# A change to a kernel

A Trainium2 kernel in raw Bass. Each change is traced through the code before it is run; then its result is given, and at the end why.

## The inputs

From the reference program:

~~~python
D_MODEL = 1024
BATCH = 1
SEQ = 256
DEPTH = 2
N_A_LAYERS = DEPTH // 2
N_B_LAYERS = DEPTH - N_A_LAYERS
RMS_EPS = 1e-6
RET_HEADS = 4
RET_QK_DIM = D_MODEL // RET_HEADS
RET_V_DIM = 2 * D_MODEL // RET_HEADS
RET_CHUNK = 128
RET_IN = 2 * RET_HEADS * RET_QK_DIM + 2 * RET_HEADS * RET_V_DIM
FFN_HIDDEN = ((8 * D_MODEL + 3 * 256 - 1) // (3 * 256)) * 256
NSA_HEADS = 16
NSA_GROUPS = 4
NSA_REP = NSA_HEADS // NSA_GROUPS
NSA_HEAD_DIM = 64
CMP_LEN = 32
CMP_STRIDE = 16
CMP_HIDDEN = 256
SEL_LEN = 64
SEL_TOPK = 16
WINDOW = 512
Q_BLOCK = 128
NSA_IN = NSA_HEADS * NSA_HEAD_DIM + 3 * NSA_HEADS
KV_SHARED_OUT = 6 * NSA_GROUPS * NSA_HEAD_DIM
REL_BUCKETS = 32
REL_MAX_DIST = 128
DEPTH_2 = 1
CTX_LEN = 256
GRID_W = 64
EPS = 1e-6
CHUNK = 128
A_GROUPS = 8
A_WIDTH = 1024
A_GROUP_DIM = A_WIDTH // A_GROUPS
N_HEADS = 16
N_KV_HEADS = 4
HEAD_DIM = 64
B_WIDTH = N_HEADS * HEAD_DIM
KV_WIDTH = N_KV_HEADS * HEAD_DIM
WINDOW_2 = 128
BLOCK = 128
ROPE_BASE = 10000.0
OFF_U = 0
def setup_inputs(seed=0):
    out = dict(first_inputs(seed))
    for name, value in second_inputs(seed + 1).items():
        if name != "x":
            out[name + "_2"] = value
    return out
def setup_inputs(seed=0):
    import zlib
    import numpy as np
    out = dict(_drawn_inputs(seed))
    spreads = {}
    factors = {'ctx_2': 8.0,
     'c_ctx_2': 8.0,
     'b_ada_2': 8.0,
     'norm1_g_2': 8.0,
     'b_merge_gate_2': 8.0,
     'gmlp_ln_g_2': 8.0,
     'gmlp_ln_b_2': 8.0,
     'b_spatial_2': 8.0,
     'attn_sink_2': 8.0,
     'w_proj_b_2': 5.398,
     'norm2_g_2': 8.0,
     'w_router_2': 3.566,
     'w_exp_gate_2': 3.777,
     'w_exp_up_2': 3.515,
     'w_exp_down_2': 3.51}
    for name, (base, spread) in spreads.items():
        noise = np.random.default_rng([zlib.crc32(name.encode()), seed]).standard_normal(out[name].shape)
        drawn = base * np.exp(spread * noise) if base else spread * noise
        out[name] = __import__('jax').numpy.asarray(drawn.astype(out[name].dtype))
    for name, factor in factors.items():
        out[name] = (out[name] * factor).astype(out[name].dtype)
    return out
~~~

## The kernel

This version passes the check below. Parts that the changes do not touch are left out, as marked.

~~~python
from contextlib import ExitStack
import numpy as np
import concourse.bass as bass
from concourse import mybir
F32 = mybir.dt.float32
F32R = mybir.dt.float32r
ALU = mybir.AluOpType
ACT = mybir.ActivationFunctionType
AX_X = mybir.AxisListType.X
P = 128
D = 1024
T = 256
DC = D // P
# ... lines 14 to 16 left out
RET_V = 2 * D // RET_HEADS
HID = ((8 * D + 3 * 256 - 1) // (3 * 256)) * 256
PAIRS = HID // 256
HEADS = 16
GROUPS = 4
HD = 64
CMP_LEN, CMP_STRIDE = 32, 16
N_CMP = (T - CMP_LEN) // CMP_STRIDE + 1
BUCKETS, MAX_DIST = 32, 128
NEG = -1e30
LEAST = 1e20
TINY = float(np.finfo(np.float32).tiny)
A_GROUPS = 8
EXPERTS = 16
CAP = 2 * T // EXPERTS
DE = 2048
WINDOW = 128
GRID_W = 64
IN2 = 5632
# ... lines 36 to 44 stand in the diff
U_F0 = U_RO + 8
U_KV = U_F0 + 3 * PAIRS
# ... lines 47 to 52 left out
U_PA = U_IN2 + IN2 // 256
U_PB = U_PA + 4
U_WO = U_PB + 4
U_END = U_WO + 4
# ... lines 57 to 86 left out
TOLD = {N_POST0: 0, N_POSTF0: 3, N_POST1: 6, N_POSTF1: 9, U_PB: 12, U_WO: 15}
SUM_BANK = {N_PRE0: 4, N_POST0: 0, N_PREF0: 4, N_POSTF0: 0, N_PRE1: 4, N_POST1: 4, N_PREF1: 0, N_POSTF1: 4,
# ... lines 89 to 95 stand in the diff
R_MASKT = R_MASK + 1
IN2_ORDER = [4, 5, 6, 7, 12, 13, 0, 1, 2, 3, 8, 9, 10, 11] + list(range(14, 22))
def program(nc, a, out):
    ctx = ExitStack()
    with ctx:
        def sb(name, shape, dtype=F32):
# ... lines 102 to 126 stand in the diff
        ones = sb("ones", [P, P])
        cs = sb("cond_silu", [P, DC, 32])
        root = sb("root", [P, T])
        rs = sb("inv_root", [P, T])
        mod = sb("mod", [P, 2, 48])
        gain = sb("mod_gain", [P, 3, DC])
        rs_tok = sb("inv_root_by_token", [P, 4])
        early = ring_tail[:, UNIT + 1024:2 * UNIT]
        w_gate = early[:, 0:384].rearrange("p (k n) -> p k n", k=DC)
        w2k = early[:, 384:640].rearrange("p (c r d) -> p c r d", c=2, r=2)
        vc = early[:, 640:896].rearrange("p (b n) -> p b n", b=2)
        kc = early[:, 896:1024].rearrange("p (g r n) -> p g r n", g=GROUPS, r=2)
# ... lines 139 to 144 stand in the diff
        table_of = sb("table_of", [P, 1])
        st = sb("softmax_stats", [P, 4, 32])
        ARENA = 62 * 256
        arena = sb("arena", [P, ARENA])
        ps = ctx.enter_context(nc.psum_tensor("ps", [P, 8, 512], F32))
        gate_dram = nc.dram_tensor("gate_turned", (D,), F32).ap()
        bias_dram = nc.dram_tensor("bias_skew", (HEADS, P, 384), F32).ap()
        def at(kb, *dims):
            n = int(np.prod(dims))
            o = int(kb * 256)
            assert o + n <= ARENA, (kb, dims)
            v = arena[:, o:o + n]
            if len(dims) == 1:
                return v
            names = "abcd"[:len(dims)]
            return v.rearrange(f"p ({' '.join(names)}) -> p {' '.join(names)}", **dict(zip(names, dims)))
# ... lines 161 to 163 left out
        def tab(name):
            o, n = TABS[name]
            return tabs[:, o:o + n]
        ident = tab("ident")
        spare = xn.rearrange("p k t -> p (k t)")
        q_r = at(0, RET_HEADS, 2, T)
# ... lines 170 to 178 stand in the diff
        sT = at(48, 2, 384)
        gs = [at(52, 512), at(54, 512)] + [xn[:, i:i + 2, :].rearrange("p a t -> p (a t)") for i in (2, 4)]
# ... lines 181 to 216 left out
        ya = at(32, DC, T)
        q_w = at(40, DC, T)
# ... lines 219 to 226 stand in the diff
        gate_rows = smalls[0:DC, P:2 * P]
# ... lines 228 to 249 stand in the diff
        lo_ready = sem("weights_lo_ready")
        xhi_ready = sem("tokens_hi_ready")
# ... lines 252 to 258 stand in the diff
        half_landed = sem("half_of_first_landed")
# ... lines 260 to 263 left out
        decay_in = sem("decay_in")
# ... lines 265 to 270 stand in the diff
        sq_ready = sem("sq_ready")
# ... lines 272 to 347 left out
        q_rot = sem("q_rot")
# ... lines 349 to 352 left out
        pab_ev = sem("pab_ev")
# ... lines 354 to 361 stand in the diff
        part_mm = sem("part_mm")
# ... lines 363 to 372 left out
        pick_set = sem("pick_set")
        xe_mm = sem("xe_mm")
        xe_ev = sem("xe_ev")
        cur_set = sem("cur_set")
# ... lines 377 to 383 left out
        moe_mm = sem("moe_mm")
# ... lines 385 to 392 left out
        def slot8(U):
            return ring[U % RING].rearrange("p (k n) -> p k n", k=8)
        def slot4(U):
            return ring[U % RING].rearrange("p (k n) -> p k n", k=4)
        def half_src(w, n0, half):
# ... lines 398 to 415 stand in the diff
        @block.sync
        def _(sp):
            def load(U, src, k, round_=0):
                dst = {8: slot8, 4: slot4, 2: slot2}[k](U) if k else ring[U % RING]
                V = U - RING
                if V in WHOLE:
                    sp.wait_ge(used, V + 1 + round_ * 6)
                elif V >= 0:
                    sp.wait_ge(lo_ready, 2 * SPLIT_NO[V] + 2 + round_ * 12)
                sp.dma_start(dst, src).then_inc(landed[U % RING], 16)
# ... lines 426 to 428 left out
            first = col_src(w_in, 256 * order[0])
            for half in range(2):
# ... lines 431 to 447 stand in the diff
                    sp.wait_ge(ss_ready, 1)
                elif n == 8:
                    sp.wait_ge(xhi_ready, X_RO + 8)
                    sp.wait_ge(xlo_ready, X_RO + 8)
                if n % 8 >= 2:
                    sp.wait_ge(ada_add, n - 1)
                r = ADA_BLOCKS[b]
                sp.dma_start(ada_slots[2 * b + n % 2],
                             ada_v[:, k, UNIT * r:UNIT * r + UNIT]).then_inc(ada_landed[n % 2], 16)
# ... lines 457 to 508 left out
            for U0, w in ((U_PA, "w_proj_a_2"), (U_PB, "w_proj_b_2"), (U_WO, "w_out_2")):
                for u in range(4):
# ... lines 511 to 542 stand in the diff
            sp.wait_ge(out_done, 32)
        def taken(eng, U, r=0):
            eng.wait_ge(used, r * 6 + (U + 1) if not isinstance(r, int) else U + 1)
        def split_hi(act, U, r=0):
            n = SPLIT_NO[U]
            act.wait_ge(landed[U % RING], r * (96 // RING) + 16 * (U // RING + 1))
            if n >= 2:
                taken(act, SPLIT_UNITS[n - 2], r)
            for q in range(2):
                c = slice(q * UNIT // 2, (q + 1) * UNIT // 2)
                act.activation(w_hi[:, n % 2, c], ring[U % RING][:, c], ACT.Copy).then_inc(hi_ready, 1)
        def split_lo(dve, U, r=0):
            n = SPLIT_NO[U]
            for q in range(2):
                c = slice(q * UNIT // 2, (q + 1) * UNIT // 2)
                dve.wait_ge(hi_ready, r * 12 + (2 * n + q + 1))
                dve.tensor_tensor(w_lo[:, n % 2, c], ring[U % RING][:, c], w_hi[:, n % 2, c],
                                  ALU.subtract).then_inc(lo_ready, 1)
        JOINTS = {N_POST0: U_F0 + 1, N_POSTF0: U_KV + 1, N_POST1: U_F1 + 1}
        def quarter_hi_split(act, U, i):
            c = slice(i * UNIT // 4, (i + 1) * UNIT // 4)
            act.activation(w_hi[:, SPLIT_NO[U] % 2, c], ring[U % RING][:, c],
                           ACT.Copy).then_inc((quarter_hi, hi_ready)[i % 2], 1)
# ... lines 566 to 583 left out
        def split_tokens_hi(act, src, ready):
            for k in range(DC):
                act.wait_ge(xn_ready, ready + k + 1)
                act.activation(x_hi[:, k, :], src[:, k, :], ACT.Copy).then_inc(xhi_ready, 1)
        def token_lo(dve, x0, src, k):
            dve.wait_ge(xhi_ready, x0 + k + 1)
            dve.tensor_tensor(x_lo[:, k, :], src[:, k, :], x_hi[:, k, :], ALU.subtract).then_inc(xlo_ready, 1)
# ... lines 591 to 611 left out
        @block.tensor
# ... lines 613 to 621 stand in the diff
                        pe.wait_ge(sq_added, 2 * n + 2)
# ... lines 623 to 633 left out
            def col_products(U, bank, place, r=0, x0=None):
# ... lines 635 to 646 left out
                mm.then_inc(used, 1)
# ... lines 648 to 651 left out
            def pair_products(U, banks, place, x0, n):
                def chunk(v, k):
# ... lines 654 to 656 left out
                    for b in range(2):
                        for i, (w, x) in enumerate(((hi, x_hi), (hi, x_lo), (lo, x_hi))):
                            left, right = place(b, w[:, k, :], x[:, k, :])
                            mm = pe.matmul(ps[:, banks[v], b * T:b * T + T], left, right,
                                           start=k == 0 and i == 0 and b == 0, stop=k == 7 and i == 2,
                                           skip_group_check=True)
# ... lines 663 to 677 left out
            def wide_tok(U, banks, half, x0=None):
# ... lines 679 to 689 left out
                mm.then_inc(used, 1)
            def row_T(U, x, banks, first, last, r=0, free=None):
# ... lines 692 to 694 left out
                for b in range(8):
                    if free and b % 2 == 0 and free[b // 2]:
                        pe.wait_ge(*free[b // 2])
# ... lines 698 to 704 left out
                mm.then_inc(used, 1)
            def row_pair(U0, u, n, x0, banks, free=None):
                pe.wait_ge(xlo_ready, x0 + u + 1)
                row_T(U0 + u, [two_chunks(v, u % 4) for v in (x_hi, x_lo)], banks, u == 0, u == n - 1,
                      free=free if u == 0 else None)
# ... lines 710 to 720 stand in the diff
            hi, lo = parts_of(U_RET)
            for k in range(8):
# ... lines 723 to 725 left out
                for b in range(2):
                    for i, (w, x) in enumerate(((hi, x_hi), (hi, x_lo), (lo, x_hi))):
                        mm = pe.matmul(ps[:, 5, b * T:b * T + T], w[:, k, b::2], x[:, k, :],
                                       start=k == 0 and i == 0 and b == 0, stop=k == 7 and i == 2,
                                       skip_group_check=True)
            mm.then_inc(used, 1)
            norm(N_PRE0)
            col_products(U_RET + 1, 7, lambda b, w, x: (w[:, b::2], x))
            pe.wait_ge(first_in, FIRST_IN)
            def ada(k):
# ... lines 736 to 742 left out
                mm.then_inc(used, 1)
# ... lines 744 to 781 left out
            for hd in range(RET_HEADS):
# ... lines 783 to 787 left out
                for e in range(4):
                    o = ps[:, 2 + e // 2, (e % 2) * T:(e % 2) * T + T]
                    c0 = hd * RET_V + e * P
                    pe.matmul(o, v_r[:, 0, c0:c0 + P], sT[:, hd % 2, 0:T], start=e % 2 == 0, stop=False,
                              skip_group_check=True)
                    mm = pe.matmul(o[:, P:T], v_r[:, 1, c0:c0 + P], sT[:, hd % 2, T:T + P], start=False, stop=True,
                                   skip_group_check=True)
# ... lines 795 to 803 left out
                for e in range(2):
                    mm = pe.matmul(ps[:, 4, 0:T], ones[:], sq[:, e, :], start=e == 0, stop=e == 1)
                mm.then_inc(oss, 1)
            for u in range(8):
                row_pair(U_RO, u, 8, X_RO, ACC[N_POST0], ((g_sc, 7), None, (g_sc, 8), (oroot, 4)))
# ... lines 809 to 815 stand in the diff
                    if j >= 2:
# ... lines 817 to 841 left out
                row_T(U0 + 32, [two_chunks(v, 0) for v in (x_hi, x_lo)], acc, False, True)
# ... lines 843 to 849 stand in the diff
                    pe.wait_ge(kv_ev, u - 1)
# ... lines 851 to 857 left out
            pe.wait_ge(rest_in, REST_IN)
# ... lines 859 to 867 left out
            for w in range(2):
                for kind in range(2):
                    take(U_W1 + 2 * w + kind)
                for c in range(8):
                    for kind in range(2):
# ... lines 873 to 875 left out
                        if c == 7:
                            mm.then_inc(used, 1)
# ... lines 878 to 951 left out
            def n_values(p):
# ... lines 953 to 961 left out
                for br in range(2):
                    for odd, o, d, g in outs:
                        pe.matmul(o, v_n[:, br, 0, d], n_pT[(2 * p + odd) % 4][:, br, 0:T], start=br == 0, stop=False,
                                  skip_group_check=True)
                    for odd, o, d, g in outs:
                        pe.matmul(o[:, P:T], v_n[:, br, 1, d], n_pT[(2 * p + odd) % 4][:, br, T:T + P], start=False, stop=False,
                                  skip_group_check=True)
                rows = slice(32 * (p % 4), 32 * (p % 4) + 32)
                pe.matmul(ps[:, 6, 0:T], vc[rows, p // 4, :], n_pc[rows, p // 4, :], start=False, stop=True,
                          skip_group_check=True).then_inc(s_pv, 2)
# ... lines 972 to 1147 left out
            def lg_partial(ks):
                for k in ks:
                    pe.wait_ge(x2_done, k // 2 + 1)
                    j = 32 * (k % 4)
                    mm = pe.matmul(ps[j:j + 32, 5, 0:T], wr_gained[:, k, :], h[:, k, :], start=k < 4, stop=k >= 4,
                                   skip_group_check=True)
                return mm
            def ss_partial(ks):
                for k in ks:
                    pe.wait_ge(sq_ready, 4 * N_MOE + k // 2 + 1)
                    j = 32 * (k % 4)
                    mm = pe.matmul(ps[j:j + 32, 4, 0:T], ones[:, 0:32], sq[:, k, :], start=k < 4, stop=k >= 4,
                                   skip_group_check=True)
                return mm
            def turn_tokens(b):
# ... lines 1163 to 1167 left out
                mm.then_inc(tok_mm, 1)
# ... lines 1169 to 1186 left out
            pe.wait_ge(r_seq, R_AFF)
# ... lines 1188 to 1194 stand in the diff
                                  ident[0:EXPERTS, 0:EXPERTS])
            mm.then_inc(r_tr, 1)
            pe.wait_ge(r_seq, R_MASKT)
            m = [e_small[:, 1, t * EXPERTS:(t + 1) * EXPERTS] for t in range(2)]
            pe.matmul(ps[:, 4, 0:2 * EXPERTS], tab("tri"), e_small[:, 1, 0:2 * EXPERTS], start=True, stop=False,
# ... lines 1200 to 1206 stand in the diff
                    pe.wait_ge(pick_set, 2)
                if j >= 6:
# ... lines 1209 to 1218 stand in the diff
                for t in range(2):
                    for half in range(2):
                        pp = slice(64 * half, 64 * half + 64)
# ... lines 1222 to 1225 left out
                if n < EXPERTS:
                    mm.then_inc(moe_mm, 1)
            def expert(e):
# ... lines 1229 to 1235 stand in the diff
                    if part and not first:
                        moe(e)
                        pe.wait_ge(e_hset, e)
                    for q in range(4):
                        w = 4 * part + q
# ... lines 1241 to 1247 stand in the diff
                                mm = pe.matmul(ps[32 * j:32 * j + 32, bank, :], xe(k)[:, e * CAP:(e + 1) * CAP],
                                               sl[:, c, 512 * j:512 * j + 512], start=k == 0, stop=k == 7)
                        mm.then_inc(e_used, 1)
                        if first and w in GATHERS:
# ... lines 1252 to 1264 left out
                for m in range(4):
                    mm = pe.transpose(ps[:, 7, m * P:m * P + P], e_hid[:, m::4], ident)
                mm.then_inc(eh_tr, 1)
                pe.wait_ge(eh_ev, e + 1)
# ... lines 1269 to 1278 stand in the diff
                            mm = pe.matmul(ps[32 * g:32 * g + 32, 6, :],
                                           e_hidT[:, m * P + 32 * (w - 8):m * P + 32 * (w - 8) + 32],
                                           sl[:, m, 512 * half:512 * half + 512],
# ... lines 1282 to 1298 stand in the diff
                    if ready:
# ... lines 1300 to 1309 left out
            def tokens_hi(posted, name):
                for k in range(DC):
                    act.wait_ge(h_ready, POST[posted] + k + 1)
                    act.activation(x_hi[:, k, :], h[:, k, :], ACT.Copy, scale=col(name, k)).then_inc(xhi_ready, 1)
# ... lines 1314 to 1320 left out
            for half in range(2):
                act.wait_ge(x_in[half], 16)
                for k in range(4 * half, 4 * half + 4):
                    act.activation(x_hi[:, k, :], h[:, k, :], ACT.Copy, scale=col("mix_pre0", k)).then_inc(xhi_ready, 1)
                act.wait_ge((half_landed, landed[0])[half], 16)
                c = slice(half * UNIT // 2, (half + 1) * UNIT // 2)
                act.activation(w_hi[:, 0, c], ring[0][:, c], ACT.Copy).then_inc(hi_ready, 1)
# ... lines 1328 to 1342 left out
            for u in range(8):
                taken(act, U_RET + 8 + u)
                if u % 2:
                    for t in range(2):
                        act.activation(v_r[:, t, 512 * (u // 2):512 * (u // 2) + 512],
                                       ps[:, ((2, 3), (5, 7))[u // 2 % 2][t], :], ACT.Copy,
                                       scale=rs_tok[:, t:t + 1]).then_inc(v_ev, 1)
# ... lines 1350 to 1361 left out
            def o_root(hd):
                act.wait_ge(oss, hd + 1)
                act.activation(root[:], ps[:, 4, 0:T], ACT.Sqrt, scale=1.0 / RET_V, bias=EPS).then_inc(oroot, 1)
# ... lines 1365 to 1372 left out
                    ada_rows_out(0, 6)
# ... lines 1374 to 1380 stand in the diff
            pair_hi(act, 0, two_chunks(o_r, 0))
# ... lines 1382 to 1391 left out
            def post(n, last, U):
                act.activation(table_of[:], ones[:, 0:1], ACT.Sqrt)
                split_hi(act, U)
                if n in JOINTS:
                    act.wait_ge(landed[(U + 1) % RING], 16 * ((U + 1) // RING + 1))
# ... lines 1397 to 1483 left out
            def v_out(u):
                taken(act, U_KV + 4 + u)
                for t in range(2):
                    ins = act.activation(v_n[:, u, t, :], ps[:, 5 + 2 * u, t * T:t * T + T], ACT.Copy,
                                         scale=rs_tok[:, 2 + t:3 + t])
# ... lines 1489 to 1507 left out
            def q_out(u):
                taken(act, U_NQ + u)
                act.activation(q_n[:, 2 * u:2 * u + 2, :],
                               ps[:, 5 if u == 0 else 7, :].rearrange("p (c t) -> p c t", c=2), ACT.Copy,
                               scale=HD ** -0.5).then_inc(nq_ev, 1)
# ... lines 1513 to 1678 left out
            act.activation(ss_part, ps[:, 4, 0:T], ACT.Copy).then_inc(ssp_ev, 1)
            act.wait_ge(fold_mm, 1)
            act.activation(st[:, 1, 0:2], ps[:, 7, 0:4:2], ACT.Sqrt, scale=1.0 / D, bias=EPS).then_inc(moe_root, 1)
# ... lines 1682 to 1686 left out
            ins.then_inc(r_exp, 1)
# ... lines 1688 to 1695 stand in the diff
                if not first:
                    act.wait_ge(e_hset, e)
                act.activation(e_silu, ps[:, 4, :], ACT.Silu).then_inc(e_act, 1)
                act.wait_ge(ep_tr, e + 1)
                if not first:
                    act.wait_ge(moe_mm, e)
                act.activation(e_pT, ps[:, 7, 0:T], ACT.Copy).then_inc(ep_ev, 1)
# ... lines 1703 to 1705 left out
            act.wait_ge(eh_tr, EXPERTS)
# ... lines 1707 to 1714 left out
        def _(dve):
# ... lines 1716 to 1720 left out
            dve.memset(ones[:], 1.0).then_inc(constants_set, 1)
# ... lines 1722 to 2288 left out
            def gathered(j):
                part, k, src = xe_place(j)
                i = 8 * (k % 2) + k // 2
                dve.wait_ge(xe_mm, j - j % 2 + 2)
# ... lines 2293 to 2299 left out
            dve.tensor_tensor(by_slot(wpick), by_slot(pick), aff.unsqueeze(3).to_broadcast([P, 2, EXPERTS, CAP]),
# ... lines 2301 to 2307 stand in the diff
                dve.wait_ge(e_used, e * E_UNITS + 8)
                if not first:
                    dve.wait_ge(eh_tr, e)
                dve.tensor_tensor(e_hid, e_silu, ps[:, 5, :], ALU.mult).then_inc(e_hset, 1)
                dve.wait_ge(eh_tr, e + 1)
                if not first:
# ... lines 2314 to 2321 stand in the diff
            dve.wait_ge(rest_in, REST_IN + 16)
            for t in range(2):
                dve.wait_ge(fin_root, 2 * t + 2)
                finished(dve.reciprocal(st[:, 1, 12 + t:13 + t], st[:, 1, 10 + t:11 + t]))
                dve.scalar_tensor_tensor(out=o_tok[:, t, :].rearrange("p (b n) -> p b n", b=2),
                                         in0=ps[:, 2 * t:2 * t + 2, :], scalar=st[:, 1, 12 + t:13 + t],
                                         in1=final_gain[:].rearrange("p (b n) -> p b n", b=2), op0=ALU.mult,
# ... lines 2329 to 2334 stand in the diff
            for u in range(8):
                pool.wait_ge(qk_rot, u + 1)
                dst = (q_r if u % 2 == 0 else k_r)[:, u // 2, :, :].rearrange("p c t -> p (c t)")
                pool.tensor_tensor(dst, rot[:, u % 2, 0, :], rot[:, u % 2, 1, :], ALU.add).then_inc(qk_done, 1)
# ... lines 2339 to 2344 left out
            for dst, src in rests:
                pool.dma_start(dst, src).then_inc(rest_in, 16)
            pool.wait_ge(brow_ev, 1)
            pool.dma_start(bias_dram, bias_rows.unsqueeze(1).to_broadcast([HEADS, P, 384])).then_inc(turned_out, 16)
# ... lines 2349 to 2357 left out
            pool.dma_start(gate_dram.rearrange("(c p) -> c p", p=P), gate_rows).then_inc(turned_out, 16)
# ... lines 2359 to 2368 left out
            for hd in range(HEADS):
                S = w_s[hd % 4]
# ... lines 2371 to 2385 stand in the diff
                if e:
# ... lines 2387 to 2393 stand in the diff
def rotary_tables():
    f = np.float32
# ... lines 2396 to 2418 left out
    return np.concatenate([parts[n].astype(f) for n in TABS], axis=1)
def decay_table():
    log_gamma = np.log(1.0 - 2.0 ** (-5.0 - np.arange(RET_HEADS)))
    rel = np.arange(T)[None, :] - np.arange(P)[:, None]
    one = [np.where(rel >= 0, np.exp(np.maximum(rel, 0) * g), 0.0) * RET_QK ** -0.5 for g in log_gamma]
    return np.concatenate([np.concatenate([m, m[:, :P]], axis=1) for m in one], axis=1).astype(np.float32)
def bucket_table(dist):
    f = np.float32
    half = BUCKETS // 2
    n = np.maximum(dist, 0)
    nf = np.maximum(n, 1).astype(f)
    large = half + (np.log(nf / f(half)) / f(np.log(MAX_DIST / half)) * f(BUCKETS - half)).astype(np.int32)
    bucket = np.where(n < half, n, np.minimum(large, BUCKETS - 1))
    bucket = np.where(dist >= 0, bucket, BUCKETS)
    return (np.arange(BUCKETS + 1)[:, None] == bucket.reshape(1, -1)).astype(f)
def kernel(**inputs):
# ... lines 2435 to 2437 left out
    def by_chunk(v):
# ... lines 2439 to 2451 stand in the diff
             "mix_post1": x["mix_norm_post"][1], "ffn_pre0": x["ffn_norm_pre"][0], "ffn_pre1": x["ffn_norm_pre"][1],
             "ffn_post0": x["ffn_norm_post"][0], "ffn_post1": x["ffn_norm_post"][1], "kv_norm": x["kv_norm"],
# ... lines 2454 to 2456 left out
    for odd, n in enumerate(("first_of_pair", "second_of_pair")):
        small[n] = ((row // CMP_W % 2 == odd) & (row % CMP_W < N_CMP)).astype(np.float32)
    columns = [by_chunk(small[n]) if n in small else pairs(x["cmp_" + n]) for n in COLS]
    tok = np.arange(P)[None, :]
    cmp_dist = np.concatenate([(P * t + tok - (CMP_STRIDE * n + CMP_LEN - 1)) for t in range(2) for n in range(N_CMP)])
# ... lines 2462 to 2468 stand in the diff
        "final_gain": x["final_g_2"],
        "late_weights": np.concatenate([in_rows(x["cmp_w2_v"]), in_rows(x["w_router_2"][0])], axis=1),
# ... lines 2471 to 2474 left out
        "nsa_w_in": x["nsa_w_in"][0], "nsa_w_out": x["nsa_w_out"][0], "w_ada_2": x["w_ada_2"][0],
# ... lines 2476 to 2483 stand in the diff
    aps = {n: nc.dram_tensor("in_" + n, v.shape, mybir.dt.from_np(v.dtype), kind="ExternalInput").ap()
           for n, v in arrays.items()}
    out = nc.dram_tensor("out", (T, D), F32, kind="ExternalOutput").ap()
# ... lines 2487 to 2489 left out
~~~

## The check

Each version is built for the chip and then run in the instruction-level simulator with its race detector on. The run must end, and the outputs must be finite and agree with the reference within bounds. A version can fail by a data race, a semaphore race, a deadlock, NaN or inf, wrong values, a read of memory that it has not written, or a refusal by the build. The simulator fills memory that was never written with NaN and refuses most reads of bytes that still belong to an earlier tile.

## Change 1, to the kernel above

~~~diff
--- before.py
+++ after.py
@@ -36,9 +36,26 @@
 UNIT = 2048
 RING = 6
 EUNIT = 4096
-ERING = 11
 E_UNITS = 12
 E_LOADS = E_UNITS * 16
+E_MEM = ("ring0", "ring1", "arena1", "late0", "late1", "arena0")
+E_FIRST = [(5, 0), (2, 0), (2, 1), (0, 0), (0, 1), (1, 0), (1, 1), (3, 0), (3, 1), (4, 1), (4, 0), (5, 0), (2, 0), (2, 1)]
+E_PLACE = E_FIRST + [((0, 1, 3, 4, 2)[(g // 2 - 7) % 5], g % 2) for g in range(len(E_FIRST), E_LOADS)]
+E_EARLY = (2, 6, 1, 4, 0, 5, 3, 7, 8, 10, 9)
+E_LATER = [(11, 1), (12, 1), (13, 1), (14, 2)] + [(g, 2) for g in range(16, E_LOADS - 2, 2)] + \
+    [(E_LOADS - 2, 1), (E_LOADS - 1, 1)]
+def expert_counts():
+    told, free, loads, holder = {}, {}, {}, {}
+    for g, n in [(g, 1) for g in E_EARLY] + E_LATER:
+        i = 2 * E_PLACE[g][0] + E_PLACE[g][1]
+        loads[i] = loads.get(i, 0) + 1
+        free[g] = max(holder.get(i + k, -1) for k in range(n)) + 1
+        for k in range(n):
+            assert E_PLACE[g + k] == (E_PLACE[g][0], E_PLACE[g][1] + k)
+            holder[i + k] = g + k
+            told[g + k] = (i, loads[i])
+    return told, free
+E_TOLD, E_FREE = expert_counts()
 GATHERS = {0: range(4, 8), 2: range(8, 12), 4: range(12, 16)}
 U_RET = 0
 U_RO = U_RET + 24
@@ -89,7 +106,7 @@
             N_IN2: 4}
 ADDED = {N_PRE0: (0,), N_POST0: (0, 3), N_PREF0: (0,), N_POSTF0: (0, 3), N_PRE1: (0,), N_POST1: (0, 3),
          N_PREF1: (0,), N_POSTF1: (0, 3)}
-FIRST_IN, BTAB_IN, REST_IN = 16, 3 * 16, 3 * 16
+FIRST_IN, BTAB_IN, REST_IN = 2 * 16, 2 * 16, 3 * 16
 LN_END = 6
 R_ROOT, R_NEG, R_AFF = 1, 4, 6
 R_MASK = R_AFF + 1 + 2 * (CAP // 8)
@@ -102,25 +119,25 @@
             return ctx.enter_context(nc.sbuf_tensor(name, shape, dtype))
         def sem(name):
             return ctx.enter_context(nc.semaphore(name))
-        ring_mem = sb("dense_ring", [P, 3, EUNIT])
-        ring_tail = sb("dense_tables", [P, EUNIT])
-        with nc.sbuf_tensor("split_operands", [P, 3, EUNIT], F32R) as split_mem:
-            pass
-        late_slots = sb("late_expert_slots", [P, 3, EUNIT])
-        w_hi_raw, w_lo_raw, x_raw = [split_mem[:, i, :] for i in range(3)]
+        ring_and_tables = sb("dense_ring_and_tables", [P, 4 * EUNIT])
+        ring_mem = ring_and_tables[:, 0:3 * EUNIT].rearrange("p (i n) -> p i n", i=3)
+        ring_tail = ring_and_tables[:, 3 * EUNIT:4 * EUNIT]
         with nc.sbuf_tensor("hidden_split", [P, 2, 2, T], F32R) as f_split:
             pass
         final_gain = sb("final_gain", [P, D])
+        with nc.sbuf_tensor("split_operands", [P, 3, EUNIT], F32R) as split_mem:
+            pass
+        late_and_tokens = sb("late_expert_slots_and_tokens", [P, 3 * EUNIT + 3 * DC * T])
+        x_raw = split_mem[:, 2, :]
         f_hi, f_lo = f_split[:, 0], f_split[:, 1]
         ring = [ring_mem[:, i // 2, (i % 2) * UNIT:(i % 2) * UNIT + UNIT] for i in range(RING)]
-        w_hi = w_hi_raw.rearrange("p (b n) -> p b n", b=2)
-        w_lo = w_lo_raw.rearrange("p (b n) -> p b n", b=2)
+        w_hi, w_lo = split_mem[:, 0:2, 0:UNIT], split_mem[:, 0:2, UNIT:2 * UNIT]
         x_hi = x_raw[:, 0:DC * T].rearrange("p (k t) -> p k t", k=DC)
         x_lo = x_raw[:, DC * T:2 * DC * T].rearrange("p (k t) -> p k t", k=DC)
         ada_rows = ring_tail[:, UNIT:UNIT + 512]
         cbias = ring_tail[:, UNIT + 512:UNIT + 1024].rearrange("p (h t n) -> p h t n", h=HEADS, t=2)
         vw_tok = ring_tail[:, UNIT + 1024:2 * UNIT].rearrange("p (k t) -> p k t", k=4)
-        tokens = sb("residual_normed_squares", [P, 3 * DC, T])
+        tokens = late_and_tokens[:, 3 * EUNIT:].rearrange("p (k t) -> p k t", t=T)
         h, xn, sq = [tokens[:, i * DC:(i + 1) * DC, :] for i in range(3)]
         cols = sb("cols", [P, N_COLS])
         tabs = sb("tabs", [P, N_TABS])
@@ -139,6 +156,7 @@
         smalls = sb("small_weights", [P, 2 * HD + DC * EXPERTS])
         w2v = smalls[:, 0:2 * HD].rearrange("p (c d) -> p c d", c=2)
         w_router = smalls[:, 2 * HD:].rearrange("p (k e) -> p k e", k=DC)
+        rel = sb("rel_ext", [33, HEADS])
         gates = sb("nsa_gates", [P, HEADS, 6])
         moe_c = sb("router_constants", [P, 64])
         sink = sb("sink", [P, HEADS])
@@ -170,9 +188,8 @@
         k_r = at(8, RET_HEADS, 2, T)
         v_r = at(16, 2, RET_HEADS * RET_V)
         o_r = at(32, 16, T)
-        bucket_cmp = at(16, 10 * P)[0:99, :]
+        bucket_cmp = at(16, 30 * P)
         bucket_rows = at(8, 384)[0:33, :]
-        rel = at(21, 3 * HEADS)[0:99, :]
         bias_rows = at(10, 384)[0:HEADS, :]
         rs_head = xn[:, 0, :]
         rot = at(48, 2, 2, 512)
@@ -219,8 +236,7 @@
         kd2 = at(48, GROUPS, 2, T)
         kw_raw = at(56, 2, 512)
         rot2 = at(60, 512)
-        h2_hi, h2_lo = [x_raw[:, i * 2 * D:(i + 1) * 2 * D].rearrange("p (t n) -> p t n", t=2) for i in range(2)]
-        pick = f_split[:].rearrange("p a b t -> p (a b t)").rearrange("p (t n) -> p t n", t=2)
+        pick = final_gain[:].rearrange("p (t n) -> p t n", t=2)
         wpick = tab("band").rearrange("p (t n) -> p t n", t=2)
         wr_gained = cs
         wr_shifted = smalls[:, 0:DC * EXPERTS].rearrange("p (k e) -> p k e", k=DC)
@@ -228,22 +244,23 @@
         wr_sum, gs2 = moe_c[:, 0:16], moe_c[:, 16:32]
         lg_const, gs_x = moe_c[:, 32:48], moe_c[:, 48:64]
         lg_part, ss_part = root[:], rs[:]
-        h_sc = xn.rearrange("p k t -> p (k t)").rearrange("p (t n) -> p t n", t=2)
         xe_low = sq.rearrange("p k t -> p (k t)").rearrange("p (k n) -> p k n", k=4)
         xe_high = at(16, 4, 512)
-        e_silu = at(40, 512)
-        e_hid = at(42, 512)
-        e_hidT = at(44, 512)
-        squared = at(40, D)
+        e_silu = at(28, 512)
+        e_hid = at(26, 512)
+        e_hidT = at(24, 512)
+        squared = at(24, D)
         o_tok = sq.rearrange("p k t -> p (k t)").rearrange("p (t n) -> p t n", t=2)
         dead = tabs[:, TABS["ret_cos"][0]:TABS["ret_cos"][0] + 5 * T]
         e_y, g2h, e_pT = dead[:, 0:512], dead[:, 512:1024], dead[:, 1024:1280]
+        token_rows = [dead[:, 0:D], at(24, D)]
         pcur = smalls[:].rearrange("p (t r s) -> p t r s", t=2, r=4)
         aff = gates[:, 0:8, :].rearrange("p h r -> p (h r)")[:, 0:32].rearrange("p (t e) -> p t e", t=2)
         lg = gates[:, 8:16, :].rearrange("p h r -> p (h r)")[:, 0:32].rearrange("p (t e) -> p t e", t=2)
         e_small = smalls[:, 0:128].rearrange("p (a n) -> p a n", a=2)
         rank_work = sq[:, 0:2, :]
-        arena_slots = [at(46, EUNIT), at(24, EUNIT), at(0, EUNIT)]
+        expert_mem = [ring_and_tables[:, i * 2 * EUNIT:(i + 1) * 2 * EUNIT] for i in range(2)] + \
+            [at(30, 2 * EUNIT)] + [late_and_tokens[:, i * 2 * EUNIT:(i + 1) * 2 * EUNIT] for i in range(2)] + [at(0, EUNIT)]
         landed = [sem(f"dense_landed{i}") for i in range(RING)]
         used = sem("dense_used")
         hi_ready = sem("weights_hi_ready")
@@ -252,7 +269,7 @@
         xlo_ready = sem("tokens_lo_ready")
         fhi_ready = sem("hidden_hi_ready")
         flo_ready = sem("hidden_lo_ready")
-        e_landed = [sem(f"expert_landed{i}") for i in range(ERING)]
+        e_landed = [sem(f"expert_landed{i}") for i in range(2 * len(E_MEM) - 1)]
         e_used = sem("expert_used")
         quarter_hi = sem("joint_weights_hi_quarter")
         x_in = [sem("x_in0"), sem("x_in1")]
@@ -265,6 +282,7 @@
         turned_out = sem("turned_out")
         turned_in = sem("turned_in")
         constants_set = sem("ones_then_condition_set")
+        rel_set = sem("rel_set")
         brow_mm = sem("brow_mm")
         brow_ev = sem("brow_ev")
         cbias_ev = sem("cbias_ev")
@@ -354,8 +372,7 @@
         merged = sem("merged")
         x2_done = sem("x2_done")
         tok_mm = sem("tok_mm")
-        h2hi_ev = sem("h2hi_ev")
-        h2lo_ev = sem("h2lo_ev")
+        rows_ev = sem("token_rows_ev")
         fold_mm = sem("fold_mm")
         wr_set = sem("wr_set")
         lgc_ev = sem("lgc_ev")
@@ -398,18 +415,15 @@
             return w.rearrange("(k p) n -> p k n", p=P)[:, 4 * half:4 * half + 4, n0:n0 + 512]
         def slot2(U):
             return ring[U % RING].rearrange("p (c n) -> p c n", c=2)
-        by_pair = [ring_mem[:, U % RING // 2, :] for U in (U_PB + 2, U_WO, U_WO + 2)]
-        e_slots = [arena_slots[0], ring_tail[:], arena_slots[1], by_pair[0], arena_slots[2]] + by_pair[1:] + [late_slots[:, i, :] for i in range(2)] + \
-            [tokens[:, 0:2 * DC, :].rearrange("p k t -> p (k t)"), late_slots[:, 2, :]]
-        assert len(e_slots) == ERING
         def xe(k):
             return xe_low[:, k, :] if k < 4 else xe_high[:, k - 4, :]
         def xe_place(j):
             part, k = divmod(j, 8)
             bank = ((6, 6, 7, 7, 5, 5, 6, 6), (6, 6, 7, 7, 6, 6, 7, 7))[part][k]
             return part, k, ps[:, bank, (k % 2) * T:(k % 2) * T + T]
-        def eslot(g, c):
-            return e_slots[g % ERING].rearrange("p (c n) -> p c n", c=c)
+        def eslot(g, n=1):
+            i, half = E_PLACE[g]
+            return expert_mem[i][:, half * EUNIT:(half + n) * EUNIT]
         def parts_of(U):
             b = SPLIT_NO[U] % 2
             return [w[:, b, :].rearrange("p (k n) -> p k n", k=8) for w in (w_hi, w_lo)]
@@ -431,17 +445,9 @@
                 k = slice(4 * half, 4 * half + 4)
                 sp.dma_start(h[:, k, :], a["x_rows"].rearrange("p (k t) -> p k t", k=DC)[:, k, :]).then_inc(x_in[half], 16)
                 sp.dma_start(slot8(U_RET)[:, k, :], first[:, k, :]).then_inc((half_landed, landed[0])[half], 16)
-            def load_expert(g):
-                e, w = divmod(g, E_UNITS)
-                u = w % 4
-                if w < 8:
-                    src = a["w_exp_gate_2" if w < 4 else "w_exp_up_2"][e]
-                    src = src.rearrange("(q p c) n -> p q c n", p=P, c=2)[:, u, :, :]
-                    dst = eslot(g, 2)
-                else:
-                    src = a["w_exp_down_2"][e].rearrange("(q p c) n -> p q c n", p=P, c=4)[:, u, :, :]
-                    dst = eslot(g, 4)
-                sp.dma_start(dst, src).then_inc(e_landed[g % ERING], 16)
+            def load_expert(g, n=1):
+                src = a["experts"][g // 2, :, g % 2 * EUNIT:(g % 2 + n) * EUNIT]
+                sp.dma_start(eslot(g, n), src).then_inc(e_landed[E_TOLD[g][0]], 16)
             def load_ada(n):
                 b, k = divmod(n, 8)
                 if n == 1:
@@ -511,32 +517,29 @@
                     load(U0 + u, row_src(a[w], u), 2)
                 if U0 == U_PB:
                     sp.wait_ge(s_mm, 2 * HEADS)
-                    load_expert(0)
+                    load_expert(2)
                     sp.wait_ge(s_pv, 2 * HEADS)
-                    load_expert(1)
+                    load_expert(6)
                     sp.wait_ge(xhi_ready, X_PA + 4)
                     sp.wait_ge(xlo_ready, X_PA + 4)
-                    load_expert(2)
+                    load_expert(1)
             sp.wait_ge(lo_ready, 2 * SPLIT_NO[U_PB + 3] + 2)
-            load_expert(3)
+            load_expert(4)
             sp.wait_ge(merged, 4)
-            load_expert(4)
-            for g, U in ((5, U_WO + 1), (6, U_WO + 3)):
+            load_expert(0)
+            for g, U in ((5, U_WO + 1), (3, U_WO + 3)):
                 sp.wait_ge(lo_ready, 2 * SPLIT_NO[U] + 2)
                 load_expert(g)
+            sp.wait_ge(used, U_END - 1)
+            load_expert(7)
             sp.wait_ge(used, U_END)
-            for g in (7, 8):
-                load_expert(g)
-            sp.wait_ge(h2lo_ev, 4)
+            load_expert(8)
+            load_expert(10)
+            sp.wait_ge(tok_mm, 4)
             load_expert(9)
-            for g in range(ERING, ERING + 5):
-                sp.wait_ge(e_used, g - ERING + 1)
-                load_expert(g)
-            sp.wait_ge(xe_mm, 16)
-            load_expert(10)
-            for g in range(ERING + 5, E_LOADS):
-                sp.wait_ge(e_used, g - ERING + 1)
-                load_expert(g)
+            for g, n in E_LATER:
+                sp.wait_ge(e_used, E_FREE[g])
+                load_expert(g, n)
             for t in range(2):
                 sp.wait_ge(fin_ev, t + 1)
                 sp.dma_start(out[t * P:t * P + P, :], o_tok[:, t, :]).then_inc(out_done, 16)
@@ -613,9 +616,6 @@
         def _(pe):
             def take(U, r=0):
                 pe.wait_ge(landed[U % RING], r * (96 // RING) + 16 * (U // RING + 1))
-            def warm(n, bank, c0):
-                for _ in range(n):
-                    pe.matmul(ps[:, bank, c0:c0 + P], ones[:], ones[:], start=True, stop=True)
             def norm(n):
                 for q in ADDED.get(n, range(4)):
                     if n in ADDED and q == 0:
@@ -710,11 +710,11 @@
             def bias_table(half):
                 if half == 0:
                     pe.wait_ge(btab_in, BTAB_IN)
-                    pe.matmul(ps[0:HEADS, 3, 0:384], rel[0:33, 0:HEADS], bucket_rows, start=True,
-                              stop=True).then_inc(brow_mm, 1)
-                for i in range(N_CMP // 3):
-                    j = half * (N_CMP // 3) + i
-                    mm = pe.matmul(ps[:, 2, i * 3 * HEADS:(i + 1) * 3 * HEADS], bucket_cmp[:, j * P:(j + 1) * P], rel[:],
+                    pe.wait_ge(rel_set, 1)
+                    pe.matmul(ps[0:HEADS, 3, 0:384], rel[:], bucket_rows, start=True, stop=True).then_inc(brow_mm, 1)
+                for i in range(N_CMP):
+                    j = half * N_CMP + i
+                    mm = pe.matmul(ps[:, 2, i * HEADS:(i + 1) * HEADS], bucket_cmp[0:33, j * P:(j + 1) * P], rel[:],
                                    start=True, stop=True)
                 mm.then_inc(brow_mm, 1)
             pe.wait_ge(constants_set, 1)
@@ -809,7 +809,6 @@
             norm(N_POST0)
             pe.wait_ge(on_ev, 4)
             bias_table(0)
-            warm(10, 1, 0)
             def ffn(f, U0, x0, n):
                 base, acc = f * PAIRS, ACC[(N_POSTF0, N_POSTF1)[f]]
                 def gu(U, j, r=0):
@@ -843,7 +842,6 @@
             ffn(0, U_F0, X_F0, N_PREF0)
             norm(N_POSTF0)
             bias_table(1)
-            warm(14, 1, 0)
             pair_products(U_KV, (1, 3), by_feature, X_KV, N_PRE1)
             for u in range(2, 6):
                 if u >= 4:
@@ -1188,7 +1186,6 @@
             for t in range(2):
                 mm = pe.transpose(ps[0:EXPERTS, 5, t * P:t * P + P], aff[:, t, :], ident)
             mm.then_inc(r_tr, 1)
-            warm(17, 6, 0)
             pe.wait_ge(r_seq, R_MASK)
             for t in range(2):
                 mm = pe.transpose(ps[:, 7, t * EXPERTS:(t + 1) * EXPERTS], rank_work[0:EXPERTS, 1, t * P:t * P + P],
@@ -1200,7 +1197,6 @@
                       skip_group_check=True)
             pe.matmul(ps[:, 4, EXPERTS:2 * EXPERTS], ones[:], m[0], start=False, stop=True,
                       skip_group_check=True).then_inc(r_pos, 1)
-            warm(3, 6, 0)
             def gather(j):
                 part, k, dst = xe_place(j)
                 if j >= 8:
@@ -1209,10 +1205,8 @@
                     pe.wait_ge(xe_ev, {6: 2, 8: 8, 10: 8, 12: 10, 14: 12}[j - j % 2])
                 c = slice(2 * P * (k // 2) + k % 2, 2 * P * (k // 2 + 1), 2)
                 for t in range(2):
-                    for i, src in enumerate((h2_hi, h2_lo)):
-                        mm = pe.matmul(dst, src[:, t, c], pick[:, t, part * T:part * T + T],
-                                       start=k % 2 == 0 and t == 0 and i == 0, stop=t == 1 and i == 1,
-                                       skip_group_check=True)
+                    mm = pe.matmul(dst, token_rows[t][:, c], pick[:, t, part * T:part * T + T],
+                                   start=k % 2 == 0 and t == 0, stop=t == 1, skip_group_check=True)
                 mm.then_inc(xe_mm, 1)
             def moe(n, told=None):
                 pe.wait_ge(ed_ev, n)
@@ -1229,7 +1223,8 @@
                 first = e == 0
                 def etake(w):
                     g = e * E_UNITS + w
-                    pe.wait_ge(e_landed[g % ERING], 16 * (g // ERING + 1))
+                    i, loads = E_TOLD[g]
+                    pe.wait_ge(e_landed[i], 16 * loads)
                 if not first:
                     pe.wait_ge(e_act, e)
                 for part, bank in ((0, 4), (1, 5)):
@@ -1241,7 +1236,7 @@
                         if first and part == 0:
                             pe.wait_ge(xe_ev, 2 * q + 2)
                         etake(w)
-                        sl = eslot(e * E_UNITS + w, 2)
+                        sl = eslot(e * E_UNITS + w).rearrange("p (c n) -> p c n", c=2)
                         for c in range(2):
                             k = 2 * q + c
                             for j in range(4):
@@ -1269,10 +1264,8 @@
                 if not first:
                     pe.wait_ge(ed_ev, e)
                 for w in range(8, 12):
-                    if e == EXPERTS - 1 and w > 8:
-                        warm(8, 5, 0)
                     etake(w)
-                    sl = eslot(e * E_UNITS + w, 4)
+                    sl = eslot(e * E_UNITS + w).rearrange("p (c n) -> p c n", c=4)
                     for m in range(4):
                         for half in range(2):
                             g = 2 * half + m % 2
@@ -1282,17 +1275,16 @@
                                            start=w == 8 and m < 2, stop=w == 11 and m >= 2)
                     mm.then_inc(e_used, 1)
             pe.wait_ge(pick_set, 1)
-            pe.wait_ge(h2lo_ev, 4)
+            pe.wait_ge(rows_ev, 4)
             for j in range(4):
                 gather(j)
             for e in range(EXPERTS):
                 expert(e)
-            warm(3, 5, 0)
             moe(EXPERTS)
         @block.scalar
         def _(act):
             act.dma_start(cols[:], a["cols"]).then_inc(cols_in, 16)
-            firsts = [(tabs[:], a["tabs"])]
+            firsts = [(tabs[:], a["tabs"]), (rel[0:32, :], a["rel_bias"])]
             assert len(firsts) * 16 == FIRST_IN
             def squares(n, src, ready=None):
                 for q in range(4):
@@ -1374,7 +1366,7 @@
             g_out(6)
             split_hi(act, U_RO)
             o_squares(3)
-            for dst, src in ((bucket_rows, a["bucket_rows"]), (bucket_cmp, a["bucket_cmp"]), (rel, a["rel_blocks"])):
+            for dst, src in ((bucket_rows, a["bucket_rows"]), (bucket_cmp[0:33, :], a["bucket_cmp"])):
                 act.dma_start(dst, src).then_inc(btab_in, 16)
             taken(act, U_RET + 23)
             act.wait_ge(og_done, 2)
@@ -1688,8 +1680,8 @@
             for b in range(4):
                 t, c = b // 2, slice((b % 2) * 512, (b % 2) * 512 + 512)
                 act.wait_ge(tok_mm, b + 1)
-                act.activation(h_sc[:, t, c], ps[:, b, :], ACT.Copy, scale=rs_tok[:, t:t + 1])
-                act.activation(h2_hi[:, t, c], ps[:, b, :], ACT.Copy, scale=rs_tok[:, t:t + 1]).then_inc(h2hi_ev, 1)
+                act.activation(token_rows[t][:, c], ps[:, b, :], ACT.Copy,
+                               scale=rs_tok[:, t:t + 1]).then_inc(rows_ev, 1)
             def expert(e):
                 first = e == 0
                 act.wait_ge(e_used, e * E_UNITS + 4)
@@ -2301,7 +2293,6 @@
                               ALU.mult).then_inc(pick_set, 1)
             for j in range(8, 16):
                 gathered(j)
-            dve.wait_ge(turned_out, 64)
             def expert(e):
                 first = e == 0
                 dve.wait_ge(e_act, e + 1)
@@ -2314,8 +2305,7 @@
                     dve.wait_ge(e_used, e * E_UNITS)
                 dve.tensor_copy(e_hidT, ps[:, 7, :]).then_inc(eh_ev, 1)
                 dve.wait_ge(e_used, e * E_UNITS + 12)
-                if not first:
-                    dve.wait_ge(moe_mm, e)
+                dve.wait_ge(*((moe_mm, e) if e else (turned_out, 64)))
                 dve.tensor_tensor(e_y, ps[:, 6, :], g2h, ALU.mult).then_inc(ed_ev, 1)
             for e in range(EXPERTS):
                 expert(e)
@@ -2329,6 +2319,8 @@
                                          op1=ALU.mult).then_inc(fin_ev, 1)
         @block.gpsimd
         def _(pool):
+            pool.memset(rel[32:33, :], NEG).then_inc(rel_set, 1)
+            pool.wait_ge(rel_set, 1)
             rests = [(early[:, 0:640], a["early_weights"]), (smalls[:], a["late_weights"]),
                      (sink[:], a["attn_sink_2"].partition_broadcast(P))]
             assert len(rests) * 16 == REST_IN
@@ -2371,15 +2363,6 @@
                 pool.wait_ge(s_inv, hd + 1)
                 pool.tensor_tensor(S, S, st[:, hd % 4, 24:26].unsqueeze(2).to_broadcast([P, 2, 512]),
                                    ALU.mult).then_inc(s_p, 1)
-            pool.wait_ge(turned_out, 32)
-            pool.wait_ge(q_rot, 5)
-            for half in range(2):
-                pool.dma_start(g2h[64 * half:64 * half + 64, :],
-                               gate_dram[512 * half:512 * half + 512].partition_broadcast(64)).then_inc(turned_out, 16)
-            for b in range(4):
-                t, c = b // 2, slice((b % 2) * 512, (b % 2) * 512 + 512)
-                pool.wait_ge(h2hi_ev, b + 1)
-                pool.tensor_tensor(h2_lo[:, t, c], h_sc[:, t, c], h2_hi[:, t, c], ALU.subtract).then_inc(h2lo_ev, 1)
             pool.wait_ge(pick_set, 3)
             def expert(e):
                 p = wpick[:, :, e * CAP:(e + 1) * CAP]
@@ -2387,7 +2370,11 @@
                     pool.wait_ge(ep_tr, e)
                 pool.tensor_copy(pcur, p.unsqueeze(2).to_broadcast([P, 2, 4, CAP])).then_inc(cur_set, 1)
             expert(0)
+            pool.wait_ge(turned_out, 32)
             pool.wait_ge(xe_mm, 16)
+            for half in range(2):
+                pool.dma_start(g2h[64 * half:64 * half + 64, :],
+                               gate_dram[512 * half:512 * half + 512].partition_broadcast(64)).then_inc(turned_out, 16)
             pool.dma_start(final_gain[:], a["final_gain"].partition_broadcast(P)).then_inc(rest_in, 16)
             for e in range(1, EXPERTS):
                 expert(e)
@@ -2439,13 +2426,9 @@
         return v.reshape(-1, P).T
     def in_rows(w):
         return w.reshape(-1, P, w.shape[1]).transpose(1, 0, 2).reshape(P, -1)
-    def by_three(table):
-        return table.reshape(33, 10, 3, P).transpose(2, 0, 1, 3).reshape(99, 10 * P)
-    rel_ext = np.concatenate([x["rel_bias"], np.full((1, HEADS), NEG, np.float32)])
-    rel_blocks = np.zeros((3, 33, 3, HEADS), np.float32)
-    for i in range(3):
-        rel_blocks[i, :, i, :] = rel_ext
-    rel_blocks = rel_blocks.reshape(99, 3 * HEADS)
+    def expert_units():
+        weights = [x[n][0].reshape(EXPERTS, 2, 2, P, EUNIT) for n in ("w_exp_gate_2", "w_exp_up_2", "w_exp_down_2")]
+        return np.stack(weights, axis=1).transpose(0, 1, 2, 4, 3, 5).reshape(E_LOADS // 2, P, 2 * EUNIT)
     def pairs(pe):
         return pe.reshape(CMP_LEN // 2, 2 * HD).T
     small = {"mix_pre0": x["mix_norm_pre"][0], "mix_pre1": x["mix_norm_pre"][1], "mix_post0": x["mix_norm_post"][0],
@@ -2462,7 +2445,7 @@
     arrays = {
         "x_rows": in_rows(x["x"][0].T), "ctxT": x["ctx_2"][0].T, "cols": np.concatenate(columns, axis=1),
         "tabs": shape_tables(), "decay": decay_table(), "bucket_rows": bucket_table(T - 1 - np.arange(384)),
-        "bucket_cmp": by_three(bucket_table(cmp_dist)), "rel_blocks": rel_blocks,
+        "bucket_cmp": bucket_table(cmp_dist), "rel_bias": x["rel_bias"],
         "early_weights": np.concatenate([in_rows(x["nsa_w_in"][0][:, HEADS * HD:])] +
                                         [np.concatenate([w, w], axis=1) for w in np.split(in_rows(x["cmp_w2_k"]), 2, axis=1)],
                                         axis=1),
@@ -2476,8 +2459,7 @@
         "w_in_2": x["w_in_2"][0], "gmlp_ln_g_2": x["gmlp_ln_g_2"][0], "gmlp_ln_b_2": x["gmlp_ln_b_2"][0],
         "w_spatialT": x["w_spatial_2"][0].transpose(2, 0, 1), "b_spatial_2": x["b_spatial_2"][0],
         "attn_sink_2": x["attn_sink_2"][0], "w_proj_a_2": x["w_proj_a_2"][0], "w_proj_b_2": x["w_proj_b_2"][0],
-        "w_out_2": x["w_out_2"][0], "w_exp_gate_2": x["w_exp_gate_2"][0],
-        "w_exp_up_2": x["w_exp_up_2"][0], "w_exp_down_2": x["w_exp_down_2"][0],
+        "w_out_2": x["w_out_2"][0], "experts": expert_units(),
     }
     arrays = {n: np.ascontiguousarray(v) for n, v in arrays.items()}
     nc = bacc.Bacc("TRN2", target_bir_lowering=False, num_devices=1, dynamic_dma_scratch_size=4096)
~~~

### Trace

1. Hunks in order.
   - Expert places: `E_PLACE`, `E_EARLY`, `E_LATER`, `E_TOLD`, `E_FREE` replace an 11-slot ring.
   - `FIRST_IN` becomes 32 and `BTAB_IN` becomes 32.
   - Memory: `ring_and_tables`, `late_and_tokens`; `w_hi`/`w_lo` interleaved in `split_mem`; `rel` gets its own tensor.
   - Arena: `bucket_cmp` is `at(16, 30*P)`; `pick` moves to `final_gain`; `e_silu`, `e_hid`, `e_hidT`, `squared` move to 24..30; `token_rows` is new.
   - Semaphores: 11 `e_landed`, `rel_set`, `rows_ev`; `h2hi_ev` and `h2lo_ev` go.
   - SP: new load order and waits, pairs loaded at once from `a["experts"]`.
   - PE: `warm` removed, bias table of 15 small matmuls per half, single fp32 gather, new expert views.
   - ACT, DVE, Pool: token rows, later `g2h` load, moved `turned_out` wait, `rel` memset.
   - Host: `expert_units`, plain bucket table.

2. Host layout of the experts. A gate row is (q, p, c) with c=2 and n=2048, so one q is 128×4096 contiguous values. `reshape(EXPERTS, 2, 2, P, EUNIT)` splits q in two, and the transpose gives [e, kind, q//2, p, q%2, 4096]. Unit g = 12e+4·kind+q sits at `g // 2`, half `g % 2`. g=5: block 2, half 1, which is up, q=1. For down, c=4 and n=1024 also make 4096. The values agree.

3. Places and counts. The eleven early loads hold g=0 (5,0), 1 (2,0), 2 (2,1), 3 (0,0), 4 (0,1), 5 (1,0), 6 (1,1), 7 (3,0), 8 (3,1), 9 (4,1), 10 (4,0). Later frees: 11 needs 1, 12 needs 2, 13 needs 3, 14/15 need 5, 16 needs 7, 18 needs 9, 20 needs 11 (holders 10 and 9), 22 needs 14, 24 needs 16. A middle trip, g=100: (50−7)%5=3, place 4, holders 90 and 91, so 92. Last: 190 needs 181 and 191 needs 182. Waits rise and each names units that PE uses before the new one, so no cycle forms.

4. Can a landed count be met by the wrong load? A pair uses the even semaphore of its place. g=14 and 15 both wait for the second load on semaphore 0; g=190 uses semaphore 8 again and g=191 the second count of semaphore 9. A new load on a semaphore follows `e_used` of a unit whose wait already covered all previous loads on it. The largest index is 10 and eleven semaphores exist. The Trainium skill warns of two DMAs in flight on one semaphore; that does not arise here.

5. Do the places match the ring? g=4 is ring pair 1 after U_PB+3, g=5 pair 2 after U_WO+1, g=3 pair 0 after U_WO+3. That requires U_PB to be 0 modulo 6. The offsets between U_KV and U_PA are left out. The old list took the pairs by `U % RING // 2`; the new three pairs follow one another cyclically, as U_PB+2, U_WO, U_WO+2 must.

6. Is g=7 early? It fills `late0` half 0, which is `split_mem[:, 0, :]`, once `used` is U_END−1. With the new `w_hi, w_lo = split_mem[:, 0:2, 0:UNIT], split_mem[:, 0:2, UNIT:2 * UNIT]`, row 0 holds both parts of even splits. The last unit must be an odd split. The visible groups are 24, 8, 33 twice, 6, 22 and fours, so an even total is plausible; the exact list is not printed. Under the old layout row 0 would have held both parities of `w_hi`, so the re-layout is what frees it. g=8 fills row 1 and g=10 fills `x_raw`, both after U_END, when `h2_hi` no longer lives there.

7. g=9 overwrites `h` and `xn` after `tok_mm` 4, where the old wait was for `h2lo_ev`. `h_sc` in `xn` is gone. PE matmuls complete in program order, by the Trainium skill's TensorE page, so products issued before the last transpose have read `h`. The exact order of `lg_partial` and the last `turn_tokens` is left out. `sq`, which holds `xe_low` and `rank_work`, begins at 16384 and lies outside late1.

8. Arena. `at(30, 8192)` is elements 7680 to 15872, exactly ARENA. `at(0, EUNIT)` ends at 16, `xe_high` is 16..24, the three hidden buffers are 24..30. g=2 lands in 46..62, as the old g=0 did. g=1 lands in 30..46 after `s_pv` and X_PA, where the old load took 24..40. `q_w` in 40..46 is released by `s_mm`, whose wait precedes the load of g=2. Any other tenant of 40..46 is not printed.

9. Token rows. ACT writes dead[0:1024] and 24..28. Gathers read them after `rows_ev` 4. `g2h` (dead 512:1024) is loaded after `xe_mm` 16, which counts all gathers. `e_hid` and `e_hidT` come after `e_used` 8, and gathers 12..15 are issued at w=4, before that. `e_y` comes after `e_used` 12. Removing `q_rot` 5 drops a guard on the table, but `xe_mm` 16 lies far beyond it.

10. `squared` now covers `e_hidT`, still read by the last down matmuls. The visible ACT wait is `eh_tr` 16, which is too early alone. But `squared` is computed from the final PSUM sums, which follow `moe(EXPERTS)`, and PE issues those after the down matmuls. It holds provided the unprinted ACT wait guards that read, as the PSUM read itself needs.

11. `pick` in `final_gain`: plain fp32 on both gather sides, so no mixed operand types. The old `pick` in `f_split` already shared these bytes. The `final_gain` DMA follows `pick_set` 3 and `xe_mm` 16 on Pool.

12. `turned_out`: bias 16, gate 32, two `g2h` loads 64. Pool reaches them after expert 0's copy and `xe_mm` 16, neither of which needs `e_y`. DVE waits 64 only at `e_y` of expert 0. No circle.

13. Bias table. `rel[0:32]` arrives by `first_in`, on which PE waits at 32; row 32 comes from the memset at a quadrant start, with `rel_set`. N_CMP is 15, columns i·16, block half·15+i, the same places as the three-block form. `brow_mm` still rises by three. `bucket_cmp` is 3840 elements, 16..31, inside the former `v_r`; the DMA follows `o_squares(3)`, which depends on the last value products. It must survive until `bias_table(1)`; writers of 21..31 during the first FFN are not printed.

14. Space grows by 64 bytes for `rel`; the merged tensors keep their totals.

15. Nothing visible fails. The riskiest accesses are the early g=7 and g=9 and the wider `bucket_cmp`; the first is closed by the interleaved `w_hi`/`w_lo` rows plus `used` U_END−1, the others by PE order as far as printed. A race through an unprinted tenant is the main remaining danger. The forecast is a pass.

Verdict before the run: it passes the check (chance of passing: 75 in 100).

### Result

The version failed with a data race.

~~~text
RaceCondition: Single-core race (core 0)
WRITE(small_weights) without proper synchronization with prior op READ(small_weights) that updates turned_out to 32, but this WRITE only waited on turned_out >= 16. The prior op is SDMA packets on SWDGE queue 0 (qPoolDynamic) engines 0,1,2,3,4,5,6,7 (#4 on engine 0).
Prior Instruction I-12621 :  PL DMACopy wait:S[lgc_ev]>=1 out=[dt.float32@gate_turned_set:[[128, 8], [1, 128]]] in=[dt.float32@small_weights_set+128:[[256, 8], [1, 128]]] queue=qPoolDynamic mode=Copy oob_is_err=True cce_op=AluOpType.bypass single_packet=False ant_dge_precooked=False  update:S[turned_out]+=16
Current Instruction I-12670 :  PL TensorCopy wait:S[pick_set]>=3 out=[dt.float32@small_weights_set:[[256, 128], [1, 256]]] in=[dt.float32@tabs_set+1714:[[2738, 128], [512, 2], [0, 4], [1, 32]]]  update:S[cur_set]++1
~~~

## Trying a fix

The earlier operation, I-12621, is Pool's DMA of `gate_rows`, `smalls[0:DC, P:2 * P]`, into `gate_dram`; it raises `turned_out` to 32. The later one, I-12670, is the `tensor_copy` into `pcur` for expert 0, which writes all 256 columns of `smalls`. It waits on `pick_set` 3, and Pool had seen `turned_out` only at 16. Queueing a DMA does not order its read before a later compute write. Before the change, `pool.wait_ge(turned_out, 32)` stood ahead of `expert(0)` for the `g2h` loads; the change moved it behind `expert(0)` with those loads. The repair must put that wait before the first `pcur` write. The loads can stay behind `xe_mm` 16, because `token_rows[0]` uses their bytes, and the earlier wait still orders their read of `gate_dram`.

~~~diff
--- before.py
+++ after.py
@@ -2370,6 +2370,6 @@
                     pool.wait_ge(ep_tr, e)
                 pool.tensor_copy(pcur, p.unsqueeze(2).to_broadcast([P, 2, 4, CAP])).then_inc(cur_set, 1)
+            pool.wait_ge(turned_out, 32)
             expert(0)
-            pool.wait_ge(turned_out, 32)
             pool.wait_ge(xe_mm, 16)
             for half in range(2):
~~~

The wait for 32 makes the gate DMA complete before any `pcur` write, and Pool's program order carries it to the `g2h` loads. No count changes. Both increments come from DMAs queued earlier on Pool, so no circle forms. The remaining risk is a second race hidden by the first, through an unprinted tenant of the wider `bucket_cmp` or the new expert places; a pass is still the likelier outcome. Chance of passing: 77 in 100.

The patched version passed the check.

The run confirms that restoring the wait ahead of the first `pcur` write removes the race, and it shows no other fault; the patched version was not run on a chip. The patch cures the fault. It gives up only the freedom to copy expert 0's values while the gate DMA is still in flight, and the late `g2h` load, the new layout and the load order stay. No other printed place needs mending.

## Why change 1 failed

The rule is from the DMA page of the Trainium skill: a DMA's full completion count shows that it has landed; here, issuing the gate DMA earlier from the same engine does not order its read before the later compute write. Before the change, the wait for 32 ahead of the `pick_set` wait protected the source of the gate DMA as well as the `g2h` loads. `pick_set` is no printed substitute. On a chip a late read would put pick values into `gate_dram`, hence into `g2h` and `e_y`. The sixteen-head loop lies between, so a hit is probably rare; not run.

The trace in hindsight. Step 12 is true in its counts but stopped short. It counted "bias 16, gate 32, two `g2h` loads 64" and noted that Pool gets there "after expert 0's copy", but asked only whether a circle forms. It did not ask what else the 32 guarded: `gate_rows = smalls[0:DC, P:2 * P]` and `pcur = smalls[:].rearrange(...)` overlap in columns 128 to 255.

Step 9 examined the removed block only for `q_rot` 5 and passed over the `turned_out` wait that moved with it. Step 8 gives `q_w` as 40..46; `at(40, DC, T)` covers 40..48, whose end the load of g=2 reaches, and the `s_mm` wait precedes both loads. Step 8 also says that any other tenant of 40..46 is not printed, but `o_r = at(32, 16, T)` is printed and covers 32..48; the message does not concern it, and the patched version passed with both placements unchanged. Step 15's "Nothing visible fails" was false, because the gate DMA, the moved wait and the overlap of `gate_rows` with `pcur` are all printed, and the places it called riskiest were not where the failure came. The patched version's pass shows no second fault behind the first.

To carry over. When a wait on a DMA's completion moves below other work, on the issuing engine or another, list every buffer that DMA reads as well as writes, with its aliases. Then check that none of the work now ahead of the wait overwrites what the DMA reads, or reads or overwrites what it writes, unless another wait already orders it.
